# A change to a kernel

A Trainium2 kernel in Tile. Each change is traced through the code before it is run; then its result is given, and at the end why.

## The inputs

From the reference program:

~~~python
D_MODEL = 1024
BATCH = 1
SEQ = 512
DEPTH = 2
D_MIX = D_MODEL
CHUNK = 128
A_GROUPS = 4
A_WIDTH = D_MIX // 4
A_HEAD = A_WIDTH // A_GROUPS
B_GROUPS = 4
B_WIDTH = D_MIX // 4
CONV_W = 3
C_HEADS = 4
C_WIDTH = D_MIX // 2
C_HEAD = C_WIDTH // C_HEADS
ROPE_BASE = 10000.0
D_PROJ = 2 * A_WIDTH + 3 * B_WIDTH + 4 * C_WIDTH
D_FF = 2816
MACARON = 0.5
EPS = 1e-6
kernel_name = "hybrid_gmlp_shortconv_retention_macaron"
_drawn_inputs = setup_inputs
def setup_inputs(seed: int = 0) -> dict:
    key = jax.random.key(seed)
    ks = jax.random.split(key, 18)
    f32 = jnp.float32
    def w(k, shape, fan_in):
        return jax.random.normal(k, shape, f32) * (fan_in ** -0.5)
    def gain(k, shape):
        return 1.0 + 0.1 * jax.random.normal(k, shape, f32)
    return {
        "x": jax.random.normal(ks[0], (BATCH, SEQ, D_MODEL), f32),
        "ffn1_norm": gain(ks[1], (DEPTH, D_MODEL)),
        "ffn1_w_gate": w(ks[2], (DEPTH, D_MODEL, D_FF), D_MODEL),
        "ffn1_w_up": w(ks[3], (DEPTH, D_MODEL, D_FF), D_MODEL),
        "ffn1_w_down": w(ks[4], (DEPTH, D_FF, D_MODEL), D_FF),
        "mix_norm": gain(ks[5], (DEPTH, D_MODEL)),
        "w_in": w(ks[6], (DEPTH, D_MODEL, D_PROJ), D_MODEL),
        "gmlp_v_norm": gain(ks[7], (DEPTH, A_WIDTH)),
        "gmlp_w_s": w(ks[8], (DEPTH, A_GROUPS, CHUNK, CHUNK), CHUNK),
        "gmlp_b_s": 1.0 + 0.1 * jax.random.normal(ks[9], (DEPTH, A_GROUPS, CHUNK), f32),
        "conv_w": w(ks[10], (DEPTH, CONV_W, B_WIDTH), CONV_W),
        "ret_gn": gain(ks[11], (DEPTH, C_WIDTH)),
        "w_out": w(ks[12], (DEPTH, D_MIX, D_MODEL), D_MIX),
        "ffn2_norm": gain(ks[13], (DEPTH, D_MODEL)),
        "ffn2_w_gate": w(ks[14], (DEPTH, D_MODEL, D_FF), D_MODEL),
        "ffn2_w_up": w(ks[15], (DEPTH, D_MODEL, D_FF), D_MODEL),
        "ffn2_w_down": w(ks[16], (DEPTH, D_FF, D_MODEL), D_FF),
        "final_norm": gain(ks[17], (D_MODEL,)),
    }
def setup_inputs(seed=0):
    import zlib
    import numpy as np
    out = dict(_drawn_inputs(seed))
    spreads = {}
    factors = {}
    for name, (base, spread) in spreads.items():
        noise = np.random.default_rng([zlib.crc32(name.encode()), seed]).standard_normal(out[name].shape)
        drawn = base * np.exp(spread * noise) if base else spread * noise
        out[name] = __import__('jax').numpy.asarray(drawn.astype(out[name].dtype))
    for name, factor in factors.items():
        out[name] = (out[name] * factor).astype(out[name].dtype)
    return out
~~~

## The kernel

This version passes the check below.

~~~python
import math
from contextlib import ExitStack
import concourse.bass as bass
import concourse.tile as tile
from concourse import bass_utils, mybir
from concourse.masks import make_identity
from concourse._compat import with_exitstack
F32 = mybir.dt.float32
F32R = mybir.dt.float32r
AF = mybir.ActivationFunctionType
ALU = mybir.AluOpType
AX = mybir.AxisListType
P = 128
D = 1024
T = 512
DEPTH = 2
FF = 2816
KT = D // P
FT = FF // P
NCH = T // P
HEADS = 4
AG = 4
AH = 64
EPS = 1e-6
KP = KT // 2
FP = FT // 2
H = T // 2
CHUNKS = ((0, 2), (2, 4), (4, 6), (6, 8), (8, 11))
A11, A12, A22, S1, S2, S3, Z4 = range(7)
G1, GM, G2 = 0, 8, 16
GV, GN, CW = 24, 26, 30
PER = 36
NPAR = DEPTH * PER
C_COS, C_SIN, C_DEC, C_XI, C_ZETA = 0, 512, 1024, 1536, 2048
NCON = 2052
@with_exitstack
def trunk(ctx, tc, xt, w_gu1, w_dn1, w_in, w_out, w_gu2, w_dn2, w_last, par, con, wst, bst, gain, out):
    nc = tc.nc
    cpool = ctx.enter_context(tc.tile_pool(name="cpool", bufs=1))
    xpool = ctx.enter_context(tc.tile_pool(name="xpool", bufs=1))
    wpool = ctx.enter_context(tc.tile_pool(name="wpool", bufs=1))
    spool = ctx.enter_context(tc.tile_pool(name="spool", bufs=2))
    pp = ctx.enter_context(tc.tile_pool(name="pp", bufs=8, space=bass.MemoryType.PSUM))
    stage = {}
    def bank(name):
        return pp.tile([P, T], F32, tag="ps", name=name)
    def big(name, dt=F32):
        return stage["pool"].tile([P, 2 * T], dt, tag="h", name=name, bufs=11)
    uid = [0]
    def uniq(s):
        uid[0] += 1
        return f"{s}{uid[0]}"
    xp = [xpool.tile([P, 2 * T], F32, tag=f"x{m}", name=f"x{m}") for m in range(KP)]
    x = [xp[k // 2][:, (k % 2) * T : (k % 2 + 1) * T] for k in range(KT)]
    pcol = cpool.tile([P, NPAR], F32, name="pcol")
    nc.scalar.dma_start(pcol, par)
    pneg = cpool.tile([P, NPAR], F32, name="pneg")
    nc.vector.tensor_scalar(pneg, pcol, -1.0, None, ALU.mult)
    ones = cpool.tile([P, P], F32, name="ones")
    nc.vector.memset(ones, 1.0)
    mhalf = cpool.tile([P, 16], F32, name="mhalf")
    nc.vector.memset(mhalf, -0.5)
    table = cpool.tile([P, 1], F32, name="table")
    nc.scalar.copy(table, mhalf[:, 0:1])
    ident = cpool.tile([P, P], F32, name="ident")
    make_identity(nc, ident)
    def parts(hi, lo, src):
        nc.scalar.copy(hi, src)
        nc.vector.tensor_tensor(lo, src, hi.bitcast(F32), ALU.subtract)
    def load(src):
        n = src.shape[-1]
        raw = wpool.tile([P, 1024], F32, tag="pt", name=uniq("raw"), bufs=3)
        w = wpool.tile([P, 2048], F32R, tag="w2", name=uniq("w"), bufs=3)
        nc.sync.dma_start(raw[:, :n], src)
        parts(w[:, :n], w[:, 1024 : 1024 + n], raw[:, :n])
        return w[:, :1024], w[:, 1024:]
    C = KP * P
    def fetch(src):
        raw = wpool.tile([P, 5 * C], F32, tag="rawq", name=uniq("rawq"), bufs=2)
        s3 = src.rearrange("p (n c) -> p n c", n=4)
        two = raw[:, : 4 * C].rearrange("p (n s c) -> p n s c", n=2, s=2)
        nc.sync.dma_start(two[:, :, 1, :], s3[:, 3:4, :].broadcast_to([P, 2, C]))
        nc.gpsimd.dma_start(
            two[:, :, 1, :], src.rearrange("p (n s c) -> p n s c", n=2, s=2)[:, :, 0, :], accum_op=ALU.add
        )
        nc.sync.dma_start(two[:, :, 0, :], s3[:, :2, :])
        nc.sync.dma_start(raw[:, 4 * C :], s3[:, 2, :])
        return raw
    def forms(raw):
        s = [raw[:, i * C : (i + 1) * C] for i in range(5)]
        d = wpool.tile([P, 6 * C], F32R, tag="w3", name=uniq("wd"), bufs=2)
        hi, lo = d[:, : 3 * C], d[:, 3 * C :]
        two = lambda t: t.rearrange("p (n c) -> p n c", n=2)
        parts(two(hi[:, : 2 * C]), two(lo[:, : 2 * C]), two(raw[:, : 4 * C])[:, :, :C])
        parts(hi[:, 2 * C :], lo[:, 2 * C :], s[4])
        nc.vector.tensor_tensor(s[4], s[1], s[4], ALU.add)
        a = wpool.tile([P, 2048], F32R, tag="w2", name=uniq("wa"), bufs=3)
        parts(a[:, : 2 * C], a[:, 2 * C :], raw[:, 3 * C :])
        nc.vector.tensor_tensor(s[2], s[4], s[2], ALU.add)
        b = wpool.tile([P, 2048], F32R, tag="w2", name=uniq("wb"), bufs=3)
        parts(b[:, : 2 * C], b[:, 2 * C :], raw[:, C : 3 * C])
        part = lambda t, n, i: (t[:, i * C : (i + 1) * C], t[:, (n + i) * C : (n + i + 1) * C])
        return {1: part(d, 3, 0), 2: part(d, 3, 1), 3: part(d, 3, 2), 7: part(a, 2, 0), 6: part(a, 2, 1),
                5: part(b, 2, 0), 4: part(b, 2, 1)}
    def load_plain(src):
        raw = wpool.tile([P, 5 * C], F32, tag="rawq", name=uniq("rawp"), bufs=2)
        nc.sync.dma_start(raw[:, : 4 * C], src)
        d = wpool.tile([P, 6 * C], F32R, tag="w3", name=uniq("wd"), bufs=2)
        e = wpool.tile([P, 2048], F32R, tag="w2", name=uniq("we"), bufs=3)
        parts(d[:, : 3 * C], d[:, 3 * C :], raw[:, : 3 * C])
        parts(e[:, :C], e[:, C : 2 * C], raw[:, 3 * C : 4 * C])
        part = lambda t, n, i: (t[:, i * C : (i + 1) * C], t[:, (n + i) * C : (n + i + 1) * C])
        return part(d, 3, 0), part(d, 3, 1), part(d, 3, 2), part(e, 1, 0)
    def mm3(ps, ah, al, bh, bl, first, last, **kw):
        nc.tensor.matmul(ps, lhsT=ah, rhs=bh, start=first, stop=False, **kw)
        nc.tensor.matmul(ps, lhsT=ah, rhs=bl, start=False, stop=False, **kw)
        nc.tensor.matmul(ps, lhsT=al, rhs=bh, start=False, stop=last, **kw)
    split = parts
    state = {}
    warm_ps = bank("warm")
    xf = [None] * KP
    def form(m, i):
        return xf[m][:, i * H : (i + 1) * H], xf[m][:, (7 + i) * H : (8 + i) * H]
    def xh(k):
        return xf[k // 2][:, (k % 2) * T : (k % 2 + 1) * T]
    def xl(k):
        return xf[k // 2][:, 2 * T + (k % 2) * T : 2 * T + (k % 2 + 1) * T]
    def scratch(i, name):
        if stage["tags"] is None:
            return big(uniq(name))
        return stage["pool"].tile([P, 2 * T], F32, tag=stage["tags"][i], name=uniq(name), bufs=2)
    def gained(m, k, gcol, hi, lo, c):
        g = pcol[:, gcol + 2 * m + k : gcol + 2 * m + k + 1]
        src = x[2 * m + k][:, c]
        nc.scalar.activation(hi, src, AF.Copy, scale=g)
        nc.vector.scalar_tensor_tensor(lo, src, g, hi.bitcast(F32), ALU.mult, ALU.subtract)
    def norm_pair(m, gcol, sums):
        f = xpool.tile([P, 14 * H], F32R, tag=f"xf{m}", name=uniq("xf"))
        xf[m] = f
        if not sums:
            for k in range(2):
                gained(m, k, gcol, xh(2 * m + k), xl(2 * m + k), slice(0, T))
            return
        gained(m, 0, gcol, f[:, :H], f[:, 7 * H : 8 * H], slice(0, H))
        gained(m, 1, gcol, f[:, H : 3 * H], f[:, 8 * H : 10 * H], slice(0, T))
    def norm_sums(m, gcol):
        f, k = xf[m], 2 * m
        w = scratch(1, "xw")
        v = scratch(0, "xv")[:, :T]
        g = gcol + k
        nc.scalar.activation(v, x[k + 1], AF.Copy, scale=pcol[:, g + 1 : g + 2])
        a12, a22 = v[:, :H], v[:, H:]
        s1, s2, s3, z4 = [w[:, i * H : (i + 1) * H] for i in range(4)]
        nc.vector.scalar_tensor_tensor(s1, x[k][:, H:], pcol[:, g : g + 1], a22, ALU.mult, ALU.subtract)
        nc.vector.scalar_tensor_tensor(s2, x[k][:, :H], pneg[:, g : g + 1], s1, ALU.mult, ALU.add)
        nc.vector.scalar_tensor_tensor(s3, s2, -1.0, a22, ALU.mult, ALU.subtract)
        nc.vector.tensor_tensor(z4, s2, a12, ALU.add)
        parts(f[:, 3 * H : 7 * H], f[:, 10 * H :], w)
    def squares(m):
        sq = scratch(1, "sq")
        nc.scalar.activation(sq, xp[m], AF.Square)
        if m == 0:
            state["acc"] = spool.tile([P, T], F32, tag="acc", name=uniq("acc"), bufs=1)
            nc.vector.tensor_tensor(state["acc"], sq[:, :T], sq[:, T:], ALU.add)
        else:
            for i in range(2):
                nc.vector.tensor_tensor(state["acc"], state["acc"], sq[:, i * T : (i + 1) * T], ALU.add)
    def norm_columns():
        acc = state["acc"]
        ps = bank(uniq("pss"))
        for n in range(NCH):
            nc.tensor.matmul(ps[:, n : n + 1], lhsT=acc[:, n * P : (n + 1) * P], rhs=ones[:, 0:1], start=True, stop=True)
        ms = spool.tile([P, NCH], F32, tag="ms", name=uniq("ms"))
        nc.vector.tensor_scalar(ms, ps[:, :NCH], 1.0 / D, EPS, ALU.mult, ALU.add)
        rc = spool.tile([P, NCH], F32, tag="rc", name=uniq("rc"))
        nc.gpsimd.tensor_tensor(rc, ms, mhalf[:, :NCH], ALU.pow)
        state["rc"] = rc
    def norm_rows():
        rc = state["rc"]
        pr = bank(uniq("psr"))
        dg = scratch(1, "dg")
        for n in range(NCH):
            d = dg[:, n * P : (n + 1) * P]
            nc.vector.tensor_scalar(d, ident, rc[:, n : n + 1], None, ALU.mult)
            nc.tensor.matmul(pr[:, n * P : (n + 1) * P], lhsT=ones, rhs=d, start=True, stop=True)
        rr = spool.tile([P, T], F32, tag="rr", name=uniq("rr"), bufs=1)
        nc.scalar.copy(rr, pr)
        state["rr"] = rr
    MOVING = {1: A11, 2: A12, 3: Z4, 4: A22, 5: S1, 6: S2, 7: S3}
    WHEN = {1: 0, 2: 1, 6: 3, 5: 4, 7: 6, 3: 9, 4: 12}
    def product(ps, n, w, first, pairs=range(KP)):
        hi, lo = w[n]
        for m in pairs:
            bh, bl = form(m, MOVING[n])
            c = slice(m * P, (m + 1) * P)
            one = first and m == pairs[0]
            nc.tensor.matmul(ps, lhsT=hi[:, c], rhs=bh, start=one, stop=False, skip_group_check=True)
            nc.tensor.matmul(ps, lhsT=hi[:, c], rhs=bl, start=False, stop=False, skip_group_check=True)
            nc.tensor.matmul(ps, lhsT=lo[:, c], rhs=bh, start=False, stop=m == pairs[-1], skip_group_check=True)
    def block_down(p, l, w_dn, d, f0, hs, first, last):
        n = len(hs)
        raw = wpool.tile([P, 1024], F32, tag="pt", name=uniq("rawd"), bufs=3)
        w = wpool.tile([P, 12 * P], F32R, tag="wdn", name=uniq("wdn"), bufs=2)
        nc.sync.dma_start(raw[:, : n * P], w_dn[l, d, :, f0 * P : (f0 + n) * P])
        parts(w[:, : n * P], w[:, 6 * P : (6 + n) * P], raw[:, : n * P])
        for f in range(n):
            hi, lo = w[:, f * P : (f + 1) * P], w[:, (6 + f) * P : (7 + f) * P]
            mm3(p, hi, lo, hs[f][0], hs[f][1], first and f == 0, last and f == n - 1)
    def add_down(d, p):
        nc.vector.scalar_tensor_tensor(x[d], p, 0.5, x[d], ALU.mult, ALU.add)
    def gate_up(w_gu, first, others, tail, from_start=False):
        quads = [(p, j) for p in range(FP) for j in range(2)]
        steps = [(7 * q + t, 0, q, n) for q in range(len(quads)) for n, t in WHEN.items()]
        steps += [(t, 1, None, work) for t, work in others]
        steps.sort(key=lambda e: e[:2])
        live, gates, raws = {}, {}, {}
        def ahead(q):
            if q < len(quads) and q not in raws:
                raws[q] = fetch(w_gu[quads[q][0], quads[q][1]])
        def begin(q):
            p, j = quads[q]
            ahead(q)
            c = stage["pool"].tile([P, 2 * T], F32, tag="gu"[j], name=uniq("gu"[j]), bufs=2)
            live[q] = {"w": forms(raws[q]), "c": c}
            ahead(q + 1)
        def quarter(q, i):
            return live[q]["c"][:, i * H : (i + 1) * H]
        def psum(q, name):
            if name not in live[q]:
                live[q][name] = bank(uniq(name))[:, :H]
            return live[q][name]
        def matmuls(q, n, pairs=range(KP)):
            name = {1: "pa", 2: "pb", 3: "pc", 4: "pa", 5: "pc", 6: "pa", 7: "pa"}[n]
            fresh_bank = name not in live[q]
            product(psum(q, name), n, live[q]["w"], fresh_bank, pairs)
        def after(q, n):
            c11, c21, c12, c22 = [quarter(q, i) for i in range(4)]
            b = live[q]
            if n == 1:
                nc.scalar.copy(c11, b["pa"])
            elif n == 2:
                nc.vector.tensor_tensor(c11, b["pb"], c11, ALU.add)
            elif n == 6:
                nc.scalar.copy(c12, b["pa"])
            elif n == 5:
                nc.scalar.copy(c22, b["pc"])
            elif n == 7:
                nc.vector.tensor_tensor(c22, c22, b["pa"], ALU.subtract)
            elif n == 3:
                nc.vector.tensor_tensor(c12, b["pc"], c12, ALU.subtract)
            else:
                nc.scalar.copy(c21, b["pa"])
                done(q)
        def done(q):
            p, j = quads[q]
            c = live.pop(q)["c"]
            if j == 0:
                c3 = c.rearrange("p (f t) -> p f t", f=2)
                rr = state["rr"].unsqueeze(1).broadcast_to([P, 2, T])
                nc.vector.tensor_tensor(c3, c3, rr, ALU.mult)
                nc.scalar.activation(c, c, AF.Silu)
                nc.vector.tensor_tensor(c3, c3, rr, ALU.mult)
                gates[p] = c
            else:
                nc.vector.tensor_tensor(c, c, gates.pop(p), ALU.mult)
                h = stage["pool"].tile([P, 4 * T], F32R, tag="hp", name=uniq("h"), bufs=4)
                parts(h[:, : 2 * T], h[:, 2 * T :], c)
                for i in range(2):
                    first.append((h[:, i * T : (i + 1) * T], h[:, (2 + i) * T : (3 + i) * T]))
        if from_start:
            norms = start(w_gu, live, done)
            skip = lambda q, n: q < 2
        else:
            begin(0)
            begin(1)
            for m in range(KP):
                for q in (0, 1):
                    for n in (1, 2):
                        ps = psum(q, ("pa", "pb")[n - 1])
                        hi, lo = live[q]["w"][n]
                        bh, bl = form(m, MOVING[n])
                        c = slice(m * P, (m + 1) * P)
                        mm3(ps, hi[:, c], lo[:, c], bh, bl, m == 0, m == KP - 1, skip_group_check=True)
            for q in (0, 1):
                for n in (1, 2):
                    after(q, n)
            norms = [norm_columns, norm_rows]
            skip = lambda q, n: q < 2 and n < 3
        for _, kind, q, n in steps:
            if kind:
                n()
                continue
            if skip(q, n):
                continue
            if q not in live:
                begin(q)
            matmuls(q, n)
            if norms:
                norms.pop(0)()
            after(q, n)
        tail()
    def start(w_gu, live, done):
        for k in range(12):
            warm = warm_ps[:, (k % 4) * P : (k % 4 + 1) * P]
            nc.tensor.matmul(warm, lhsT=ones, rhs=ones, start=True, stop=True)
        pool = stage["pool"]
        extra = pool.tile([P, 4 * T], F32R, tag="hp", name="a21", bufs=4)
        a21 = [(extra[:, m * H : (m + 1) * H], extra[:, (4 + m) * H : (5 + m) * H]) for m in range(KP)]
        weights = {}
        for m in range(KP):
            nc.sync.dma_start(xp[m], xt[:, 2 * m : 2 * m + 2, :])
            norm_pair(m, G1, True)
            gained(m, 0, G1, a21[m][0], a21[m][1], slice(H, T))
            if m == 0:
                weights[0] = load_plain(w_gu[0, 0])
        weights[1] = load_plain(w_gu[0, 1])
        for j in range(2):
            b11, b21, b22, b12 = weights[j]
            ps = [bank(uniq("pg")) for _ in range(2)]
            for m in range(KP):
                c = slice(m * P, (m + 1) * P)
                kw = {"skip_group_check": True}
                for i, w in ((0, b21), (1, b22)):
                    hi, lo = xf[m][:, H : 3 * H], xf[m][:, 8 * H : 10 * H]
                    mm3(ps[i], w[0][:, c], w[1][:, c], hi, lo, m == 0, False, **kw)
                for i, w in ((0, b11), (1, b12)):
                    for t, a in ((slice(0, H), form(m, A11)), (slice(H, T), a21[m])):
                        mm3(ps[i][:, t], w[0][:, c], w[1][:, c], a[0], a[1], False, m == KP - 1, **kw)
            c = pool.tile([P, 2 * T], F32, tag="gu"[j], name=uniq("gu"[j]), bufs=2)
            for i in range(2):
                nc.scalar.copy(c[:, i * T : (i + 1) * T], ps[i])
            live[j] = {"c": c}
            for m in (2 * j, 2 * j + 1):
                norm_sums(m, G1)
        for m in range(KP):
            squares(m)
        def rows():
            norm_rows()
            done(0)
            done(1)
        return [lambda: None, norm_columns, rows]
    def schedule(l, w_dn, hs):
        def run(d, p0, p1):
            p = bank(uniq("pdn"))
            block_down(p, l, w_dn, d, 2 * p0, hs[2 * p0 : 2 * p1], True, True)
            add_down(d, p)
        return [
            (14 * p1 + 10 + 3.5 * d, lambda d=d, p0=p0, p1=p1: run(d, p0, p1))
            for p0, p1 in CHUNKS[:-1] for d in range(KT)
        ]
    def ffn(l, w_gu, w_dn, after):
        with tc.tile_pool(name=uniq("ffn"), bufs=1, reuse_waits="tile") as pool:
            stage["pool"], stage["tags"] = pool, "gu"
            hs, opened = [], {}
            p0, p1 = CHUNKS[-1]
            f0, f1, f2 = 2 * p0, 2 * p1 - 2, 2 * p1
            def open_block(d):
                opened[d] = bank(uniq("pdn"))
                block_down(opened[d], l, w_dn, d, f0, hs[f0:f1], True, False)
            others = schedule(l, w_dn, hs)
            others += [(14 * p1 + t, lambda d=d: open_block(d)) for d, t in enumerate((0, 3, 6, 7))]
            def tail():
                for d in range(KT):
                    if d in opened:
                        block_down(opened[d], l, w_dn, d, f1, hs[f1:f2], False, True)
                    else:
                        opened[d] = bank(uniq("pdn"))
                        block_down(opened[d], l, w_dn, d, f0, hs[f0:f2], True, True)
                    add_down(d, opened[d])
                    after(d)
            gate_up(w_gu[l], hs, others, tail, l == 0 and w_gu is w_gu1)
    def last_ffn(l, w_gu, w_dn):
        pool = ctx.enter_context(tc.tile_pool(name="last", bufs=1, reuse_waits="tile"))
        stage["pool"], stage["tags"] = pool, "gu"
        xtok, hs, ps = {}, [], {}
        p0, p1 = CHUNKS[-1]
        f0, nf = 2 * p0, 2 * (p1 - p0)
        deps = spool.tile([P, 1], F32, tag="deps", name=uniq("deps"))
        nc.vector.memset(deps, D * EPS)
        def turn(s):
            pt = [bank(uniq("pxt")) for _ in range(NCH)]
            for n in range(NCH):
                for j in range(4):
                    nc.tensor.transpose(pt[n][:, j * P : (j + 1) * P], x[4 * s + j][:, n * P : (n + 1) * P], ident)
            tok = [xpool.tile([P, 2 * T], F32, tag=f"x{2 * s + j}", name=uniq("xtok")) for j in range(2)]
            for n in range(NCH):
                xtok[n, s] = tok[n // 2][:, (n % 2) * T : (n % 2 + 1) * T]
                nc.scalar.copy(xtok[n, s], pt[n])
        def part(w, f, n, s):
            hi, lo = w
            t, c = slice(n * P, (n + 1) * P), slice(s * T, (s + 1) * T)
            if (n, s) not in ps:
                ps[n, s] = bank(uniq("pdn"))
            h = hs[f0 + f]
            mm3(ps[n, s], h[0][:, t], h[1][:, t], hi[:, c], lo[:, c], f == 0, f == nf - 1)
        def whole(f):
            w = load(w_last[f0 + f])
            for n in range(NCH):
                for s in range(2):
                    part(w, f, n, s)
        def tail():
            for s in range(2):
                turn(s)
            for f in range(nf - 3):
                whole(f)
            ws = [load(w_last[f0 + f]) for f in range(nf - 3, nf)]
            gt = pool.tile([P, 2 * T], F32, tag="g", name="gn", bufs=2)
            gn = [gt[:, s * T : (s + 1) * T] for s in range(2)]
            nc.sync.dma_start(gt, gain.broadcast_to([P, D]))
            nc.vector.tensor_scalar(gt, gt, D**0.5, None, ALU.mult)
            for n in range(NCH):
                ss = spool.tile([P, 2], F32, tag="ss", name=uniq("ss"))
                ot = pool.tile([P, 2 * T], F32, tag="u", name=uniq("o"), bufs=2)
                sq = pool.tile([P, 2 * T], F32, tag="g", name=uniq("sq"), bufs=2)
                o = [ot[:, s * T : (s + 1) * T] for s in range(2)]
                for s in range(2):
                    for f in range(nf - 3, nf):
                        part(ws[f - nf + 3], f, n, s)
                    y = xtok[n, s]
                    nc.vector.scalar_tensor_tensor(y, ps[n, s], 0.5, y, ALU.mult, ALU.add)
                    nc.scalar.activation(sq[:, s * T : (s + 1) * T], y, AF.Square, accum_out=ss[:, s : s + 1])
                    nc.vector.tensor_tensor(o[s], y, gn[s], ALU.mult)
                r = spool.tile([P, 1], F32, tag="r", name=uniq("r"))
                nc.vector.scalar_tensor_tensor(r, ss[:, 0:1], ss[:, 1:2], deps, ALU.add, ALU.add)
                rf = spool.tile([P, 1], F32, tag="rf", name=uniq("rf"))
                nc.gpsimd.tensor_tensor(rf, r, mhalf[:, 0:1], ALU.pow)
                nc.scalar.activation(o[0], o[0], AF.Copy, scale=rf)
                nc.vector.tensor_scalar(o[1], o[1], rf, None, ALU.mult)
                for s in range(2):
                    nc.sync.dma_start(out[n * P : (n + 1) * P, s * T : (s + 1) * T], o[s])
        gate_up(w_gu[l], hs, schedule(l, w_dn, hs), tail)
    def mixer(l, after):
        with tc.tile_pool(name=uniq("mix"), bufs=1, reuse_waits="tile") as pool:
            stage["pool"], stage["tags"] = pool, None
            mixing(l, after)
    def mixing(l, after):
        base = l * PER
        ct = wpool.tile([P, 6 * C], F32, tag="w3", name=uniq("ct"), bufs=2)
        nc.sync.dma_start(ct[:, :NCON], con)
        side = wpool.tile([P, 6 * C], F32, tag="w3", name=uniq("side"), bufs=2)
        rt, av = side[:, : 2 * T], side[:, 2 * T : 4 * T]
        wsm = wpool.tile([P, 12 * P], F32, tag="wdn", name=uniq("ws"), bufs=2)
        ws = wsm[:, : AG * P].rearrange("p (g t) -> p g t", g=AG)
        nc.sync.dma_start(ws, wst[l])
        bs = [wsm[:, AG * P + j * P : AG * P + (j + 1) * P] for j in range(2)]
        for g in range(AG):
            nc.sync.dma_start(
                bs[g // 2][(g % 2) * AH : (g % 2 + 1) * AH, :], bst[l, g : g + 1, :].broadcast_to([AH, P])
            )
        for g in range(AG):
            nc.gpsimd.affine_select(
                out=ws[:, g, :], in_=ws[:, g, :], compare_op=ALU.is_ge, fill=0.0, base=0,
                pattern=[[1, P]], channel_multiplier=-1,
            )
        def temp(name):
            return stage["pool"].tile([P, T], F32, tag="y", name=uniq(name), bufs=2)
        def project(block, name):
            hi, lo = load(w_in[l, block])
            p = bank(uniq(name))
            for k in range(KT):
                c = slice(k * P, (k + 1) * P)
                mm3(p, hi[:, c], lo[:, c], xh(k), xl(k), k == 0, k == KT - 1)
            return p
        def project_tokens(block, name):
            ps = [bank(uniq(name)) for _ in range(NCH)]
            for j in range(4):
                hi, lo = load(w_in[l, block + j])
                for n in range(NCH):
                    t = slice(n * P, (n + 1) * P)
                    for k in (2 * j, 2 * j + 1):
                        c = slice((k % 2) * T, (k % 2 + 1) * T)
                        mm3(ps[n], xh(k)[:, t], xl(k)[:, t], hi[:, c], lo[:, c], k == 0, k == KT - 1)
            return ps
        qk = [big(uniq("q")) for _ in range(2)] + [big(uniq("k")) for _ in range(2)]
        head = lambda w, h: qk[2 * w + h // 2][:, (h % 2) * T : (h % 2 + 1) * T]
        ahead = [project(0, "pqk")]
        norm_columns()
        ahead.append(project(1, "pqk"))
        norm_rows()
        rc, rr = state["rc"], state["rr"]
        for w in range(2):
            for h in range(HEADS):
                p = ahead.pop(0) if ahead else project(4 * w + h, "pqk")
                if w == 0 and h == 0:
                    nc.vector.tensor_tensor(rt[:, :T], ct[:, C_COS : C_COS + T], rr, ALU.mult)
                    nc.vector.tensor_tensor(rt[:, T : 2 * T], ct[:, C_SIN : C_SIN + T], rr, ALU.mult)
                o = head(w, h)
                s = temp("rs")
                nc.vector.tensor_tensor(o, p, rt[:, :T], ALU.mult)
                nc.vector.tensor_tensor(s[:64, :], p[64:, :], rt[64:, T : 2 * T], ALU.mult)
                nc.vector.tensor_tensor(s[64:, :], p[:64, :], rt[:64, T : 2 * T], ALU.mult)
                nc.vector.tensor_tensor(o, o, s, ALU.add)
        vt = [big(uniq("vt")) for _ in range(2)]
        tok = lambda tiles, n: tiles[n // 2][:, (n % 2) * T : (n % 2 + 1) * T]
        for n, p in enumerate(project_tokens(8, "pv")):
            nc.scalar.activation(tok(vt, n), p, AF.Copy, scale=rc[:, n : n + 1])
        sc = [big(uniq("sc")) for _ in range(2)]
        for n in range(NCH):
            p = bank(uniq("psc"))
            t = slice(n * P, (n + 1) * P)
            for h in range(HEADS):
                nc.tensor.matmul(p[:, h * P : (h + 1) * P], lhsT=head(1, h)[:, t], rhs=head(0, h)[:, t], start=True, stop=True)
            nc.vector.tensor_tensor(tok(sc, n), p, ct[:, C_DEC : C_DEC + T], ALU.mult)
        qx = qk[:2]
        for h in range(HEADS):
            nc.vector.tensor_tensor(
                qx[h // 2][:, (h % 2) * T + P : (h % 2 + 1) * T].rearrange("p (n t) -> p n t", n=NCH - 1),
                head(0, h)[:, P:].rearrange("p (n t) -> p n t", n=NCH - 1),
                ct[:, C_XI + h * P : C_XI + (h + 1) * P].unsqueeze(1).broadcast_to([P, NCH - 1, P]),
                ALU.mult,
            )
        kz = [big(uniq("kz")) for _ in range(2)]
        for n in range(NCH - 1):
            p = bank(uniq("pkt"))
            for h in range(HEADS):
                nc.tensor.transpose(p[:, h * P : (h + 1) * P], head(1, h)[:, n * P : (n + 1) * P], ident)
            nc.vector.tensor_tensor(
                tok(kz, n).rearrange("p (h d) -> p h d", h=HEADS),
                p.rearrange("p (h d) -> p h d", h=HEADS),
                ct[:, C_ZETA : C_ZETA + HEADS].unsqueeze(2).broadcast_to([P, HEADS, P]),
                ALU.mult,
            )
        ys = [None] * KT
        hi, lo = load(w_in[l, 16])
        hi2, lo2 = load(w_in[l, 17])
        for n in range(NCH):
            p = bank(uniq("pav"))
            t = slice(n * P, (n + 1) * P)
            for k in range(KT):
                wh, wl = (hi, lo) if k < 4 else (hi2, lo2)
                c = slice((k % 4) * 256, (k % 4 + 1) * 256)
                mm3(p[:, :256], xh(k)[:, t], xl(k)[:, t], wh[:, c], wl[:, c], k == 0, k == KT - 1)
            nc.scalar.activation(av[:, n * 256 : (n + 1) * 256], p[:, :256], AF.Gelu_apprx_tanh, scale=rc[:, n : n + 1])
        st = [big(uniq("st")) for _ in range(2)]
        for n in range(NCH - 1):
            p = bank(uniq("pkv"))
            for h in range(HEADS):
                c = slice(h * P, (h + 1) * P)
                nc.tensor.matmul(p[:, c], lhsT=tok(kz, n)[:, c], rhs=tok(vt, n)[:, c], start=True, stop=True)
            if n == 0:
                nc.scalar.copy(tok(st, 0), p)
            else:
                for h in range(HEADS):
                    c = slice(h * P, (h + 1) * P)
                    gamma = math.exp(P * math.log1p(-(2.0 ** (-5 - h))))
                    nc.vector.scalar_tensor_tensor(tok(st, n)[:, c], tok(st, n - 1)[:, c], gamma, p[:, c], ALU.mult, ALU.add)
        layernorm(av, av, NCH * AG, AH)
        sg = [big(uniq("sg")) for _ in range(2)]
        for n, p in enumerate(project_tokens(12, "pg")):
            nc.scalar.activation(tok(sg, n), p, AF.Silu, scale=rc[:, n : n + 1])
        for n in range(NCH):
            p = bank(uniq("pret"))
            t = slice(n * P, (n + 1) * P)
            for h in range(HEADS):
                c = slice(h * P, (h + 1) * P)
                nc.tensor.matmul(p[:, c], lhsT=tok(sc, n)[:, c], rhs=tok(vt, n)[:, c], start=True, stop=n == 0)
                if n:
                    nc.tensor.matmul(
                        p[:, c], lhsT=qx[h // 2][:, (h % 2) * T + n * P : (h % 2) * T + (n + 1) * P],
                        rhs=tok(st, n - 1)[:, c], start=False, stop=True,
                    )
            yn = temp("yn")
            layernorm(yn, p, HEADS, P)
            nc.vector.tensor_tensor(tok(sg, n), yn, tok(sg, n), ALU.mult)
        def conv(j):
            z = big(uniq("z"))
            p = project(18 + j, "pcg")
            nc.vector.tensor_tensor(z[:, :T], p, rr, ALU.mult)
            p = project(20 + j, "pxin")
            nc.vector.tensor_tensor(z[:, :T], p, z[:, :T], ALU.mult)
            nc.vector.tensor_tensor(z[:, :T], z[:, :T], rr, ALU.mult)
            w = lambda i: pcol[:, base + CW + 2 * i + j : base + CW + 2 * i + j + 1]
            o = z[:, T:]
            nc.vector.tensor_scalar(o, z[:, :T], w(2), None, ALU.mult)
            nc.vector.scalar_tensor_tensor(o[:, 1:], z[:, : T - 1], w(1), o[:, 1:], ALU.mult, ALU.add)
            nc.vector.scalar_tensor_tensor(o[:, 2:], z[:, : T - 2], w(0), o[:, 2:], ALU.mult, ALU.add)
            nc.vector.tensor_tensor(o, o, rr, ALU.mult)
            p = project(22 + j, "pbg")
            nc.vector.tensor_tensor(o, p, o, ALU.mult)
            y = big(uniq("yb"), F32R)
            split(y[:, :T], y[:, T:], o)
            ys[2 + j] = y
        conv(0)
        psv = [bank(uniq("psv")) for _ in range(2)]
        for g in range(AG):
            for n in range(NCH):
                nc.tensor.matmul(
                    psv[g // 2][(g % 2) * AH : (g % 2 + 1) * AH, n * P : (n + 1) * P],
                    lhsT=av[:, n * 256 + g * AH : n * 256 + (g + 1) * AH], rhs=ws[:, g, :], start=True, stop=True,
                )
        sv = big(uniq("sv"))
        for j in range(2):
            nc.vector.scalar_tensor_tensor(
                sv[:, j * T : (j + 1) * T].rearrange("p (n t) -> p n t", n=NCH),
                psv[j].rearrange("p (n t) -> p n t", n=NCH),
                pcol[:, base + GV + j : base + GV + j + 1],
                bs[j].unsqueeze(1).broadcast_to([P, NCH, P]),
                ALU.mult, ALU.add,
            )
        conv(1)
        for h in range(HEADS):
            p = bank(uniq("pyt"))
            for n in range(NCH):
                nc.tensor.transpose(p[:, n * P : (n + 1) * P], tok(sg, n)[:, h * P : (h + 1) * P], ident)
            y = big(uniq("yc"), F32R)
            g = pcol[:, base + GN + h : base + GN + h + 1]
            nc.scalar.activation(y[:, :T], p, AF.Copy, scale=g)
            nc.vector.scalar_tensor_tensor(y[:, T:], p, g, y.bitcast(F32)[:, :T], ALU.mult, ALU.subtract)
            ys[4 + h] = y
        for j in range(2):
            p = project(24 + j, "pu")
            u = temp("u")
            nc.vector.tensor_tensor(u, p, rr, ALU.mult)
            nc.scalar.activation(u, u, AF.Gelu_apprx_tanh)
            b = temp("ya")
            nc.vector.tensor_tensor(b, u, sv[:, j * T : (j + 1) * T], ALU.mult)
            y = big(uniq("yu"), F32R)
            split(y[:, :T], y[:, T:], b)
            ys[j] = y
        order = [4, 5, 6, 7, 2, 3, 0, 1]
        for d in range(KT):
            hi, lo = load(w_out[l, d])
            p = bank(uniq("pout"))
            for i, k in enumerate(order):
                c = slice(k * P, (k + 1) * P)
                mm3(p, hi[:, c], lo[:, c], ys[k][:, :T], ys[k][:, T:], i == 0, i == KT - 1)
            nc.vector.tensor_tensor(x[d], x[d], p, ALU.add)
            after(d)
    def layernorm(dst, src, groups, width):
        s3 = src.rearrange("p (g d) -> p g d", g=groups)
        d3 = dst.rearrange("p (g d) -> p g d", g=groups)
        n = groups * width
        mean = spool.tile([P, groups], F32, tag="mean", name=uniq("mean"))
        nc.vector.tensor_reduce(mean, s3, AX.X, ALU.add)
        nc.vector.tensor_scalar(mean, mean, 1.0 / width, None, ALU.mult)
        nc.vector.tensor_tensor(d3, s3, mean.unsqueeze(2).broadcast_to([P, groups, width]), ALU.subtract)
        sq = big(uniq("lsq"))
        nc.scalar.activation(sq[:, :n], dst, AF.Square)
        var = spool.tile([P, groups], F32, tag="var", name=uniq("var"))
        nc.vector.tensor_reduce(var, sq[:, :n].rearrange("p (g d) -> p g d", g=groups), AX.X, ALU.add)
        nc.vector.tensor_scalar(var, var, 1.0 / width, EPS, ALU.mult, ALU.add)
        rs = spool.tile([P, groups], F32, tag="rs", name=uniq("rs"))
        nc.gpsimd.tensor_tensor(rs, var, mhalf[:, :groups], ALU.pow)
        nc.vector.tensor_tensor(d3, d3, rs.unsqueeze(2).broadcast_to([P, groups, width]), ALU.mult)
    def part_and_squares(col, sums):
        def f(d):
            if d % 2:
                norm_pair(d // 2, col, sums)
                if sums:
                    norm_sums(d // 2, col)
                squares(d // 2)
        return f
    for l in range(DEPTH):
        base = l * PER
        ffn(l, w_gu1, w_dn1, part_and_squares(base + GM, False))
        mixer(l, part_and_squares(base + G2, True))
        if l + 1 < DEPTH:
            ffn(l, w_gu2, w_dn2, part_and_squares(base + PER + G1, True))
        else:
            last_ffn(l, w_gu2, w_dn2)
def _constants(np):
    half = P // 2
    inv = (np.float32(10000.0) ** (-np.arange(half, dtype=np.float32) / np.float32(half))).astype(np.float32)
    ang = np.arange(T, dtype=np.float32)[None, :] * inv[:, None]
    cos, sin = np.cos(ang).astype(np.float32), np.sin(ang).astype(np.float32)
    con = np.zeros((P, NCON), np.float32)
    con[:, C_COS : C_COS + T] = np.concatenate([cos, cos])
    con[:, C_SIN : C_SIN + T] = np.concatenate([sin, -sin])
    log_g = np.log1p(-np.exp2(-5.0 - np.arange(HEADS, dtype=np.float64)))
    i = np.arange(P, dtype=np.float64)
    diff = i[None, :] - i[:, None]
    scale = P**-0.5
    for h in range(HEADS):
        dec = np.where(diff >= 0, np.exp(log_g[h] * np.maximum(diff, 0.0)), 0.0) * scale
        con[:, C_DEC + h * P : C_DEC + (h + 1) * P] = dec
        con[:, C_XI + h * P : C_XI + (h + 1) * P] = np.exp(log_g[h] * (i + 1.0))[None, :]
        con[:, C_ZETA + h] = np.exp(log_g[h] * (P - 1 - i)) * scale
    return con
def _layout(np, inp):
    f = lambda n: np.asarray(inp[n])
    arrays = {"xt": f("x").reshape(T, KT, P).transpose(2, 1, 0)}
    for i in (1, 2):
        gu = np.stack([f(f"ffn{i}_w_{n}") for n in ("gate", "up")], 1).reshape(DEPTH, 2, KP, 2, P, FP, 2, P)
        gu = [gu[:, :, :, j, :, :, k].transpose(0, 4, 1, 3, 2, 5) for j, k in ((0, 0), (1, 0), (1, 1), (0, 1))]
        arrays[f"w_gu{i}"] = np.stack(gu, 4).reshape(DEPTH, FP, 2, P, 2048)
        dn = f(f"ffn{i}_w_down").reshape(DEPTH, FT, P, KT, P).transpose(0, 3, 2, 1, 4)
        arrays[f"w_dn{i}"] = dn.reshape(DEPTH, KT, P, FT * P)
    arrays["w_last"] = f("ffn2_w_down")[DEPTH - 1].reshape(FT, P, D)
    arrays["gain"] = f("final_norm").reshape(1, D)
    w = f("w_in")
    cols = lambda a, n: w[:, :, a : a + n]
    wide = lambda a, n, b: cols(a, n).reshape(DEPTH, b, KT // b, P, n).transpose(0, 1, 3, 2, 4).reshape(DEPTH, b, P, 1024)
    tall = lambda a, b: cols(a, b * P).reshape(DEPTH, KT, P, b, P).transpose(0, 3, 2, 1, 4).reshape(DEPTH, b, P, 1024)
    c0 = 1280
    arrays["w_in"] = np.concatenate(
        [tall(c0, 8), wide(c0 + 1024, 512, 4), wide(c0 + 1536, 512, 4), wide(256, 256, 2),
         tall(768, 4), tall(512, 2), tall(0, 2)], 1)
    arrays["w_out"] = f("w_out").reshape(DEPTH, KT, P, KT, P).transpose(0, 3, 2, 1, 4).reshape(DEPTH, KT, P, 1024)
    per = lambda a, n: a.reshape(n, P).T
    par = []
    for l in range(DEPTH):
        par += [per(f("ffn1_norm")[l], 8), per(f("mix_norm")[l], 8), per(f("ffn2_norm")[l], 8),
                per(f("gmlp_v_norm")[l], 2), per(f("ret_gn")[l], 4), per(f("conv_w")[l], 6)]
    arrays["par"] = np.concatenate(par, 1)
    arrays["con"] = _constants(np)
    arrays["wst"] = f("gmlp_w_s").transpose(0, 3, 1, 2)
    arrays["bst"] = f("gmlp_b_s")
    return arrays
_ARGS = ["xt", "w_gu1", "w_dn1", "w_in", "w_out", "w_gu2", "w_dn2", "w_last", "par", "con", "wst", "bst", "gain"]
def kernel(**inputs):
    import numpy as np
    import concourse.bacc as bacc
    from concourse.bass_utils import run_bass_kernel_spmd as run
    nc = bacc.Bacc("TRN2", target_bir_lowering=False, num_devices=1, dynamic_dma_scratch_size=4096)
    laid = _layout(np, inputs)
    arrays, args = {}, []
    for name in _ARGS:
        a = np.ascontiguousarray(laid[name])
        arrays[f"in_{name}"] = a
        args.append(nc.dram_tensor(f"in_{name}", a.shape, mybir.dt.from_np(a.dtype), kind="ExternalInput").ap())
    args.append(nc.dram_tensor("out_0", (T, D), F32, kind="ExternalOutput").ap())
    with tile.TileContext(nc) as tc:
        trunk(tc, *args)
    r = run(nc, [arrays], core_ids=[0])
    return r.results[0]["out_0"].reshape(1, T, D)
~~~

## The check

Each version is built for the chip and then run in the instruction-level simulator with its race detector on. The run must end, and the outputs must be finite and agree with the reference within bounds. A version can fail by a data race, a semaphore race, a deadlock, NaN or inf, wrong values, a read of memory that it has not written, or a refusal by the build. The simulator fills memory that was never written with NaN and refuses most reads of bytes that still belong to an earlier tile. Tile gives a tile its slot at its first write; tiles of one tag take their slots in the order in which the code first writes them, while other ready work may be reordered; a deadlock over slots is found when the kernel is built. The race detector takes semaphore waits and drains, with what follows from them, as order. Queue order serves between TensorE's matmuls and transposes, except in the row-tile case below; on another engine it does not order a compute instruction's write after an earlier compute instruction's read, whatever the distance. It also counts as data races, when nothing orders them, two engines on one PSUM bank and 32-partition quadrant, reads included; two matmuls from different row tiles of one tiling mode into one bank and quadrant; and two Pool instructions in which different Q7 cores both read or both write the same 16 partitions, the cores being counted from each operand's start partition. A wait on an engine's compute instruction covers its earlier compute instructions. Most reads of SBUF or PSUM bytes last written under another tensor's name are refused, padding included.

## Change 1, to the kernel above

~~~diff
--- before.py
+++ after.py
@@ -68,10 +68,11 @@
         nc.scalar.copy(hi, src)
         nc.vector.tensor_tensor(lo, src, hi.bitcast(F32), ALU.subtract)
     def load(src):
-        n = src.shape[-1]
+        n = src.shape[-1] * (src.shape[1] if len(src.shape) == 3 else 1)
         raw = wpool.tile([P, 1024], F32, tag="pt", name=uniq("raw"), bufs=3)
         w = wpool.tile([P, 2048], F32R, tag="w2", name=uniq("w"), bufs=3)
-        nc.sync.dma_start(raw[:, :n], src)
+        to = raw[:, :n] if len(src.shape) == 2 else raw[:, :n].rearrange("p (d c) -> p d c", d=src.shape[1])
+        nc.sync.dma_start(to, src)
         parts(w[:, :n], w[:, 1024 : 1024 + n], raw[:, :n])
         return w[:, :1024], w[:, 1024:]
     C = KP * P
@@ -314,6 +315,8 @@
             if m == 0:
                 weights[0] = load_plain(w_gu[0, 0])
         weights[1] = load_plain(w_gu[0, 1])
+        for m in range(KP):
+            norm_sums(m, G1)
         for j in range(2):
             b11, b21, b22, b12 = weights[j]
             ps = [bank(uniq("pg")) for _ in range(2)]
@@ -330,15 +333,14 @@
             for i in range(2):
                 nc.scalar.copy(c[:, i * T : (i + 1) * T], ps[i])
             live[j] = {"c": c}
-            for m in (2 * j, 2 * j + 1):
-                norm_sums(m, G1)
         for m in range(KP):
             squares(m)
         def rows():
             norm_rows()
             done(0)
             done(1)
-        return [lambda: None, norm_columns, rows]
+        wait = lambda: None
+        return [wait] * 5 + [norm_columns] + [wait] * 2 + [rows]
     def schedule(l, w_dn, hs):
         def run(d, p0, p1):
             p = bank(uniq("pdn"))
@@ -360,9 +362,13 @@
             others = schedule(l, w_dn, hs)
             others += [(14 * p1 + t, lambda d=d: open_block(d)) for d, t in enumerate((0, 3, 6, 7))]
             def tail():
+                hi, lo = load(w_dn[l, :4, :, f1 * P : f2 * P].rearrange("d p c -> p d c"))
                 for d in range(KT):
                     if d in opened:
-                        block_down(opened[d], l, w_dn, d, f1, hs[f1:f2], False, True)
+                        for i in range(2):
+                            c = slice((2 * d + i) * P, (2 * d + i + 1) * P)
+                            h = hs[f1 + i]
+                            mm3(opened[d], hi[:, c], lo[:, c], h[0], h[1], False, i == 1)
                     else:
                         opened[d] = bank(uniq("pdn"))
                         block_down(opened[d], l, w_dn, d, f0, hs[f0:f2], True, True)
~~~

### Trace

1. The hunks in order.
 - `load`: `n` becomes the product of the last dim and dim 1 for a 3-D source, and the DMA target becomes a 3-D view of `raw`. Tags `pt` and `w2`.
 - `start`: all four `norm_sums(m, G1)` move before the `j` loop. Scratch tags `g` and `u`, and `xf[m]` columns 3H:7H and 10H:14H.
 - `start`, after the copies: the two-per-`j` `norm_sums` are removed.
 - `start`, return: the list goes from three entries to nine, `[wait] * 5 + [norm_columns] + [wait] * 2 + [rows]`.
 - `ffn.tail`: one `load` of a strided slice of `w_dn` replaces four `block_down` calls for the opened banks. Tags `pt`, `w2` are used instead of `pt`, `wdn`.

2. `load` with the new slice. `w_dn[l, :4, :, f1 * P : f2 * P]` has p0=8, p1=11, so f1=20, f2=22. The shape is [4, 128, 256], rearranged to [128, 4, 256]. Then `n` = 256 * 4 = 1024, and `raw[:, :1024]` viewed as (d c) with d=4 is [128, 4, 256]. Shapes match; dim 0 is partitions, so the partition rule of the Trainium skill's SBUF page holds. All 1024 columns of each half of `w` are written by `parts` before use. For 2-D sources the old path remains: `n = src.shape[-1]`.

3. Tail indices. For d=0..3 and i=0,1, `c` is columns (2d+i)*128; at d=3, i=1 it is 896:1024. Element (d, i*128 + col) of the slice is block f1+i of row d, which is what `block_down` took with `f0=f1`. `hs[f1 + i]` gives hs[20] and hs[21], appended by `done(21)`, which runs before `tail()`. `mm3(..., False, i == 1)` continues the open group in `opened[d]`, whose f=0 matmul started with `first=True`. The values are unchanged.

4. Moved `norm_sums`. It reads `x[2m]`, `x[2m+1]`, loaded by the `xp[m]` DMA, and `pcol`, `pneg`. It writes `f[:, 3 * H : 7 * H]` and `f[:, 10 * H :]`; `w` is 2T = 4H wide, so widths agree. `norm_pair` wrote the disjoint :3H and 7H:10H. The block products read only A11, the H:3H columns and `a21`. No overlap, and Tile orders the rest.

5. Slots of `g` and `u` in `start`, two each (`bufs=2`). Now `xv` 0–3 take `g` and `xw` 0–3 take `u`, each released after its `parts` or sums. Then `c` for j=0 takes `g` and `c` for j=1 takes `u`. After that the four `sq` tiles of `squares` take `u`. Each `sq` is released once `acc` has read it, and they rotate through the slot that c1 leaves free. Nothing in the `sq` chain needs `rr`. No blockage to this point.

6. When is c1 (quad 1, tag `u`) released? Its last accesses are in `done(1)`: `nc.vector.tensor_tensor(c, c, gates.pop(p), ALU.mult)` and the `parts` into `h`. `gates[0]` comes from `done(0)`, which reads `state["rr"]`. Both calls sit in `rows()`, after `norm_rows()`. So c1 keeps one `u` slot until `rr` exists.

7. Hand run of the norm pops in `gate_up`, with `skip` true for q < 2. Neither skipped steps nor `others` pop. Steps sorted by time:
 - t=14 (2,1): pop 1, wait
 - t=15 (2,2): pop 2, wait
 - t=17 (2,6): pop 3, wait
 - t=18 (2,5): pop 4, wait
 - t=20 (2,7): pop 5, wait
 - t=21 (3,1): pop 6, `norm_columns`
 - t=22 (3,2): pop 7, wait
 - t=23 (2,3): pop 8, wait
 - t=24 (3,6): pop 9, `rows`

 The times are 7q plus the WHEN offset: 14+9=23 for (2,3), 21+3=24 for (3,6). The first `others` entry is at 14*2+10=38, so it plays no part.

8. What does quad 3 take before pop 9? `quads[3]` is (1, 1), so `begin(3)` at t=21 makes `c` with `tag="gu"[j]` = `u`. Its first write is `nc.scalar.copy(c11, b["pa"])` in `after(3, 1)`, still at t=21, three pops ahead of `rows`. That write takes the second `u` slot, freed by the last `sq`. Now `u` holds c1 and c3.

9. Then `norm_rows` runs: `dg = scratch(1, "dg")`, with `stage["tags"]` equal to "gu", so tag `u`, `bufs=2`. Its first write is `nc.vector.tensor_scalar(d, ident, rc[:, n : n + 1], None, ALU.mult)`. It needs a slot from c1 or c3.
 - c1 is released after `done(1)`, which needs `gates[0]`, which needs `rr`, which is copied from `pr`, which is filled by matmuls reading `dg`.
 - c3 is released after `done(3)`, which reads `gates[1]` from `done(2)`, which reads `state["rr"]` as well.

 Both paths lead back to `dg`: a cycle.

10. Could reordering break it, by writing `dg` before c3? Tiles of one tag are first written in code order, and c3's first write at t=21 precedes `dg`'s at t=24. Does c3 have another way out? Its later writes at n=2, 6, 5, 7, 3, 4 all end in `done(3)`, the only place that pops it. The cycle is closed on every schedule.

11. The same count for the earlier list, `[lambda: None, norm_columns, rows]`: `rows` was at pop 3, t=17 (2,6), before quad 3 began. There `u` held only c1, and `dg` took the other slot. c2 sits in tag `g` with c0, which needs no third slot. That agrees with the earlier version passing, and shows the delay as the cause.

12. PSUM at pop 9: pa, pb, pc of quads 2 and 3, then `psr`, with `pss` already read: at most eight banks of `bufs=8`. No second deadlock is needed or found there. For `others` and `tail`, the new `load` adds one user of `w2` (three slots), released after the four opened banks; nothing feeds back.

13. Ranking. The tail load and the moved sums close on shapes, values and order. The nine-entry list pushes `dg` behind c3 in a two-slot tag whose other tile waits for `dg` itself. This is certain on every schedule and is met while the kernel is built, before any simulation. Forecast: a deadlock over the slots of tag `u`.

Verdict before the run: it deadlocks (chance of passing: 3 in 100).

### Result

The version deadlocked.

~~~text
DeadlockException: Deadlock detected!
Tile wdn87_942 (needed by I-944, InstTensorCopy from kernel.py::68) is waiting for a slot of tag 'wdn' of pool 'wpool' (bufs=2); all of that tag's slots are held by wdn73_788, wdn77_850.
Tile rawd105_1158 (needed by I-1160, InstDMACopy from kernel.py::205) is waiting for a slot of tag 'pt' of pool 'wpool' (bufs=3); all of that tag's slots are held by rawd101_1096, rawd86_941, rawd91_1004.
Tile dg51_534 (needed by I-535, InstTensorScalarPtr from kernel.py::185) is waiting for a slot of tag 'u' of pool 'ffn1' (bufs=2); all of that tag's slots are held by u25_341, u40_452.
Tile wd65_714 (needed by I-715, InstTensorCopy from kernel.py::68) is waiting for a slot of tag 'w3' of pool 'wpool' (bufs=2); all of that tag's slots are held by wd41_453, wd56_597.
Tile rawq82_881 (needed by I-882, InstDMACopy from kernel.py::83) is waiting for a slot of tag 'rawq' of pool 'wpool' (bufs=2); all of that tag's slots are held by rawq59_610, rawq68_727.
If the tiles on a line above must be live at the same time, raise bufs= for their tag or give some of them another tag.
  line 728, in kernel: with tile.TileContext(nc) as tc:
~~~

## Trying a fix

Step 9 found it: `dg51_534` waits for tag `u` of pool `ffn1` (bufs=2), held by `u25_341` and `u40_452`, the c1 and c3 of that cycle. The nine-entry list set it off. The repair must make `rows` precede c3's first write; the other message lines queue behind it.

~~~diff
--- before.py
+++ after.py
@@ -341,5 +341,5 @@
             done(1)
         wait = lambda: None
-        return [wait] * 5 + [norm_columns] + [wait] * 2 + [rows]
+        return [wait] * 2 + [norm_columns, wait, rows]
     def schedule(l, w_dn, hs):
         def run(d, p0, p1):
~~~

`rows` now comes at pop 5, t=20, before quad 3 begins. `dg` takes the slot left by the last `sq` while c1 holds the other; once the matmuls into `pr` have read `dg`, its slot is free for c3. Both norm calls still run one or two pops later than before change 1. PSUM needs three quad-2 banks plus `pss` and `psr`, well within eight. The remaining risk is a fault in the moved sums or the 3-D tail load that the deadlock hid; their shapes, slots and order close, so it is small. Chance of passing: 91 in 100.

The patched version passed the check.

The run confirms that `rows` at pop 5 breaks the cycle, and that the moved sums and the 3-D tail load pass along with it; the patched version was not run on a chip. The patch cures the fault for the check. It gives up part of the delay: `norm_columns` goes from pop 6 to 3, `rows` from 9 to 5. "The repair must make `rows` precede c3's first write" is too strong: a tag with a free slot for `dg` would also break this cycle. Tag `g` would not do, since c0 and c2 hold its two slots at pop 9 and both wait for `rr`.

## Why change 1 failed

The deciding rule is that a tag has `bufs` slots, given in the order of the first writes, and that a tile cannot get a slot whose every holder waits for that tile's own result. The two slots come from `bufs=2` in the code, and the order from the stated check. Before the change the third pop ran `rows` while quad 1's tile was the only one waiting for `rr` in tag `u`.

On a chip. The build stops while the instructions are being ordered, so no program exists and nothing reaches a chip.

The trace in hindsight. Steps 7 to 10 decided it, and the message names the predicted tag and both predicted holders.

Step 12 is false in "pa, pb, pc of quads 2 and 3": at the ninth pop, time 24, quad 3 has only `pa` and `pb`, since its `pc` is first used by n=5 at time 25. The bound of eight banks still holds.

The moved `norm_sums` and the tail's strided `load` (steps 2 to 5, and the later part of step 12) stand unchanged in the patched version, which passes, so those doubts are settled for the check. Step 10 rests on the stated first-write order.

To carry over. When a callback is delayed in a hand-ordered schedule, list which tiles of its scratch tag get their first write before the new point, and check whether any of them can be freed without that callback's own result.
